# A change to a kernel

A Trainium2 kernel in Tile. Each change is traced through the code before it is run; then its result is given, and at the end why.

## The inputs

From the reference program:

~~~python
D_MODEL = 1024
BATCH = 1
SEQ = 1024
DEPTH = 1
GLA_HEADS = 4
GLA_DK = D_MODEL // 2 // GLA_HEADS
GLA_DV = D_MODEL // GLA_HEADS
GLA_RANK = 16
GLA_GATE_NORM = 16.0
GDN_HEADS = 8
GDN_DK = D_MODEL // GDN_HEADS
GDN_DV = D_MODEL // GDN_HEADS
CONV_K = 4
CHUNK = 64
D_FF = 4 * D_MODEL
EPS = 1e-6
GLA_QK = GLA_HEADS * GLA_DK
GLA_V = GLA_HEADS * GLA_DV
GDN_QK = GDN_HEADS * GDN_DK
GDN_V = GDN_HEADS * GDN_DV
GDN_CONV_DIM = 2 * GDN_QK + GDN_V
IN_WIDTHS = (GLA_QK, GLA_QK, GLA_V, GLA_V, GLA_RANK,
             GDN_CONV_DIM, GDN_V, GDN_HEADS, GDN_HEADS,
             D_MODEL, D_MODEL)
IN_DIM = 2 * GLA_QK + 2 * GLA_V + GLA_RANK + GDN_CONV_DIM + GDN_V + 2 * GDN_HEADS + 2 * D_MODEL
kernel_name = 'hybrid_gla_gdn_gated_merge_block'
_drawn_inputs = setup_inputs
def setup_inputs(seed: int = 0) -> dict:
    key = jax.random.key(seed)
    ks = jax.random.split(key, 24)
    L, D = DEPTH, D_MODEL
    f32 = jnp.float32
    def nrm(k, shape, scale):
        return jax.random.normal(k, shape, f32) * scale
    def gain(k, n):
        return 1.0 + 0.02 * jax.random.normal(k, (L, n), f32)
    dt = jnp.exp(jax.random.uniform(ks[13], (L, GDN_HEADS), f32, np.log(1e-3), np.log(1e-1)))
    return {
        'x': jax.random.normal(ks[0], (BATCH, SEQ, D), f32),
        'c': jax.random.normal(ks[1], (BATCH, D), f32),
        'ada_w': nrm(ks[2], (L, D, 6 * D), D ** -0.5),
        'ada_b': nrm(ks[3], (L, 6 * D), 0.02),
        'pre_mix_w': gain(ks[4], D),
        'post_mix_w': gain(ks[5], D),
        'pre_mlp_w': gain(ks[6], D),
        'post_mlp_w': gain(ks[7], D),
        'w_in': nrm(ks[8], (L, D, IN_DIM), D ** -0.5),
        'gla_w_lr': nrm(ks[9], (L, GLA_RANK, GLA_QK), GLA_RANK ** -0.5),
        'gla_b_lr': nrm(ks[10], (L, GLA_QK), 0.1),
        'gla_onorm_w': gain(ks[11], GLA_DV),
        'gdn_conv_w': nrm(ks[12], (L, CONV_K, GDN_CONV_DIM), CONV_K ** -0.5),
        'gdn_a_log': jnp.log(jax.random.uniform(ks[14], (L, GDN_HEADS), f32, 1.0, 16.0)),
        'gdn_dt_bias': dt + jnp.log(-jnp.expm1(-dt)),
        'gdn_onorm_w': gain(ks[15], GDN_DV),
        'w_branch_gla': nrm(ks[16], (L, GLA_V, D), GLA_V ** -0.5),
        'w_branch_gdn': nrm(ks[17], (L, GDN_V, D), GDN_V ** -0.5),
        'w_out': nrm(ks[18], (L, D, D), D ** -0.5),
        'mlp_w1': nrm(ks[19], (L, D, D_FF), D ** -0.5),
        'mlp_w2': nrm(ks[20], (L, D_FF, D), D_FF ** -0.5),
    }
def setup_inputs(seed=0):
    import zlib
    import numpy as np
    out = dict(_drawn_inputs(seed))
    spreads = {}
    factors = {'pre_mix_w': 3.241,
     'post_mix_w': 4.996,
     'pre_mlp_w': 19.06,
     'post_mlp_w': 24.034,
     'gla_onorm_w': 31.208,
     'gdn_onorm_w': 32.409,
     'gla_b_lr': 3.012}
    for name, (base, spread) in spreads.items():
        noise = np.random.default_rng([zlib.crc32(name.encode()), seed]).standard_normal(out[name].shape)
        drawn = base * np.exp(spread * noise) if base else spread * noise
        out[name] = __import__('jax').numpy.asarray(drawn.astype(out[name].dtype))
    for name, factor in factors.items():
        out[name] = (out[name] * factor).astype(out[name].dtype)
    return out
~~~

## The kernel

This version passes the check below. Parts that the changes do not touch are left out, as marked.

~~~python
from contextlib import ExitStack, nullcontext
import concourse.bass as bass
import concourse.tile as tile
from concourse import mybir
from concourse.masks import make_identity
from concourse._compat import with_exitstack
F32 = mybir.dt.float32
F32R = mybir.dt.float32r
I32 = mybir.dt.int32
U32 = mybir.dt.uint32
AF = mybir.ActivationFunctionType
ALU = mybir.AluOpType
# ... lines 13 to 16 left out
NT = 8
EPS = 1e-6
# ... lines 19 to 21 left out
class InOrder:
    def __init__(self, tc, engine):
        self.tc, self.engine, self.strict, self.last, self.recent = tc, engine, False, None, None
    def __getattr__(self, name):
        fn = getattr(self.engine, name)
# ... lines 27 to 37 left out
def block_kernel(ctx: ExitStack, tc: tile.TileContext, x, c, ada_w, ada_b, pre_mix_w, post_mix_w,
# ... lines 39 to 44 left out
    cp = ctx.enter_context(tc.tile_pool(name="cp", bufs=1))
    sm = ctx.enter_context(tc.tile_pool(name="sm", bufs=3))
# ... lines 47 to 50 left out
    dr = ctx.enter_context(tc.tile_pool(name="dr", bufs=1, space=DRAM))
    V, A, G, T = engines = [InOrder(tc, e) for e in (nc.vector, nc.scalar, nc.gpsimd, nc.tensor)]
    DMA, ST = InOrder(tc, nc.sync), nc.scalar
# ... lines 54 to 58 left out
    def t4(shape=(128, 1024), dt=F32, p="t", tag="w4"):
        return w4.tile(list(shape), dt, tag=tag, name=nm(p), bufs=tag_bufs[tag])
    def pmt():
        return pm.tile([128, 1024], F32, tag="pm", name=nm("pm"))
    def pat(shape=(128, 512)):
        return pa.tile(list(shape), F32, tag="pa", name=nm("pa"))
    def dump(name, src, dst=None):
        if dbg and name in dbg:
            DMA.dma_start(dbg[name] if dst is None else dst(dbg[name]), src)
    def rsqrt(v, n, rt=None):
        if rt:
            r, t = rt
        elif n == 64:
            r, t = t4((128, n), p="rs"), t4((128, n), p="rt")
        else:
            r, t = small(n, "rs"), small(n, "rt")
        V.tensor_scalar(t.bitcast(I32), v.bitcast(I32), 1, None, ALU.logical_shift_right)
        V.tensor_scalar(r.bitcast(I32), t.bitcast(I32), -1.0, float(0x5F3759DF), ALU.mult, ALU.add)
        V.tensor_mul(t, r, r)
        V.tensor_mul(t, t, v)
        V.scalar_tensor_tensor(t, t, -10.0 / 3, t, ALU.add, ALU.mult)
        V.scalar_tensor_tensor(r, t, 5.0, r, ALU.add, ALU.mult)
        V.tensor_mul(t, r, r)
        V.scalar_tensor_tensor(t, t, -27.0 / 1024, v, ALU.mult, ALU.mult)
        last["rs"] = V.scalar_tensor_tensor(r, t, 9.0 / 16, r, ALU.add, ALU.mult).ins
        return r
    def small(n, p="s", bufs=3, dt=F32):
        return sm.tile([128, n], dt, tag=f"{p}{n}", name=nm(p), bufs=bufs)
# ... lines 87 to 93 left out
        A.activation(t, ps, AF.Tanh, scale=0.5)
        for h_ in (slice(0, 512), slice(512, 1024)):
# ... lines 96 to 98 left out
        A.activation(dst, src, AF.Tanh, scale=0.5)
# ... lines 100 to 120 left out
    ident = cp.tile([128, 128], F32, name="ident")
# ... lines 122 to 140 left out
    quad = cp.tile([128, 4, 32], F32, name="quad")
# ... lines 142 to 174 left out
    def x_sq(i):
        A.activation(xT[i], xs[i], AF.Square, accum_out=ssq[:, i:i + 1])
    def x_root(i0, n):
        v = small(n, "xv")
        V.tensor_scalar(v, ssq[:, i0:i0 + n], 1.0 / D, EPS, ALU.mult, ALU.add)
        return rsqrt(v, n)
# ... lines 181 to 183 left out
    def x_tr(i, ds):
        for d in ds:
            T.transpose(banks[d][:, i % 4 * 128:(i % 4 + 1) * 128], xs[i][:, d * 128:(d + 1) * 128], ident)
    def x_copy(E, g, d):
        h_ = slice(g * 512, (g + 1) * 512)
        (A.copy if E is A else V.tensor_copy)(xT[d][:, h_], banks[d])
    accs, pac, pcol = {}, {}, {}
    def ada_pe(p):
        pac[p] = pat()
# ... lines 193 to 196 left out
    def ada_out(p):
        accs[p] = t4((128, 512), p="acc", tag="hd" if p else "w4")
        A.copy(accs[p], pac[p])
    def ada_fin(p):
        pcol[p] = pat()
        for i in range(4):
            T.matmul(pcol[p][:, i:i + 1], accs[p][:, i * 128:(i + 1) * 128], ones[:, 0:1], start=True, stop=True)
    def ada_cols(p):
        d = slice(2 * p, 2 * p + 2)
# ... lines 206 to 210 left out
    def high(p):
        for d in (2 * p, 2 * p + 1):
            hH[d] = t4(dt=F32R, p="hH")
            for c_ in (slice(0, 512), slice(512, 1024)) if d == 0 else (slice(0, 1024),):
                A.activation(hH[d][:, c_], xT[d][:, c_], AF.Identity, scale=am1[:, d:d + 1], bias=sh1[:, d:d + 1])
    def low(p):
        for d in (2 * p, 2 * p + 1):
# ... lines 218 to 221 left out
            dump("hT", hs[d], lambda t, d=d: t[d * 128:(d + 1) * 128, :])
# ... lines 223 to 228 left out
    def warm(ap, n):
        for _ in range(n):
            T.transpose(ap, ident, ident)
    cols, ps, ps2 = pat(), pmt(), pmt()
    banks = [ps[:, 0:512], ps[:, 512:1024], ps2[:, 0:512], ps2[:, 512:1024], pat(), pat(), pat(), None]
# ... lines 234 to 239 left out
    T.transpose(cols[:, :95], vt, ident[:95, :95])
    T.transpose(cols[:, 128:224], cvt, ident[:96, :96])
# ... lines 242 to 249 left out
    blr, gon, don = vcol[:, 88:92], vcol[:, 92:94], vcol[:, 94:95]
# ... lines 251 to 253 left out
    banks[7] = pat()
# ... lines 255 to 267 left out
    ps, ps2 = pmt(), pmt()
    banks = [ps[:, 0:512], ps[:, 512:1024], ps2[:, 0:512], ps2[:, 512:1024], pat(), pat(), None, None]
# ... lines 270 to 282 left out
    A.copy(wk[0][0], raw_k[:, :, 0:128])
    banks[6:8] = [pat(), pat()]
# ... lines 285 to 287 left out
    A.copy(wk[1][0], raw_k[:, :, 128:256])
# ... lines 289 to 294 left out
    def at(dt, fn):
        agenda.append((clock[0] + dt, len(agenda) + uid[0] * 100000, fn))
        agenda.sort(key=lambda e: e[:2])
        uid[0] += 1
    def run_due():
        while agenda and agenda[0][0] <= clock[0]:
            fn = agenda.pop(0)[2]
            with tc.issue_after(last["pe"]):
                fn()
# ... lines 304 to 309 left out
    def conv_w_tile(raw_ap, shape, tag="wt", E=G, src=None):
        wH = t4(shape, F32R, "wH", tag)
        wL = t4(shape, F32R, "wL", tag)
        A.copy(wH, raw_ap)
        if src is None:
            E.tensor_tensor(wL, raw_ap, wH.bitcast(F32), ALU.subtract)
        else:
            A.activation(wL, raw_ap, AF.Copy, scale=-1.0)
# ... lines 318 to 321 left out
    def mm3(ps_ap, wh, wl, xh, xl, first, end):
        T.matmul(ps_ap, wh, xh, start=first, stop=False)
        T.matmul(ps_ap, wh, xl, start=False, stop=False)
        last["pe"] = T.matmul(ps_ap, wl, xh, start=False, stop=end).ins
# ... lines 326 to 336 left out
    def conv_w_later(raw_ap, shape, dh, dl, src=None):
        w = [None, None]
        def high():
            w[0] = t4(shape, F32R, "wH", "wt")
            A.copy(w[0], raw_ap)
        def low():
# ... lines 343 to 345 left out
            else:
                A.activation(w[1], raw_ap, AF.Copy, scale=-1.0)
# ... lines 348 to 351 left out
    def splits():
# ... lines 353 to 355 left out
        first = next(e for e, p_ in enumerate(plan) if p_[1] == C_DQ)
        for e, (w, c0, n, kt, E) in enumerate(plan):
# ... lines 358 to 379 left out
        ps = pmt()
# ... lines 381 to 387 left out
    def first_tiles():
        pk, pl = [pmt(), pmt()], [pat(), pat()]
# ... lines 390 to 392 left out
        def mm(w, d, wlo, hlo, start, stop):
            for hf in range(2):
                hs_ = slice(hf * 512, (hf + 1) * 512)
# ... lines 396 to 418 left out
        for p in range(1, 4):
# ... lines 420 to 426 left out
            if p == 1:
                A.copy(wS[:, :, 0:32], raw_lba)
            for fn in f[1:]:
                fn()
# ... lines 431 to 443 left out
        for hf in range(2):
            A.copy(sb2[:, hf * 512:(hf + 1) * 512], pl[hf][0:64, :])
# ... lines 446 to 474 left out
    def gates_small(sb):
# ... lines 476 to 484 left out
        def g3():
            A.activation(beta, bt, AF.Tanh, scale=0.5)
            V.tensor_scalar(at_, at_, dtb, None, ALU.add)
        def g4():
            A.activation(e, at_, AF.Abs)
            A.activation(e, e, AF.Exp, scale=-1.0)
# ... lines 491 to 517 left out
        def g12():
            z["ps"] = pat()
            for i, src in enumerate((beta, gc, kse)):
                T.transpose(z["ps"][:, i * 64:(i + 1) * 64], src, ident[:64, :64])
        def g13():
            A.activation(gcN, z["ps"][:, 64:128], AF.Copy, scale=-1.0)
            A.activation(beC, z["ps"][:, 64:128], AF.Exp)
            for i, dst in ((0, betaC), (2, ksC)):
                V.tensor_copy(dst, z["ps"][:, i * 64:(i + 1) * 64])
            dump("beta", beta)
            dump("gc", gc)
        for t, fn in ((3, g3), (4, g4), (5, g5), (6, g6), (8, g8), (9, g9), (10, g10), (12, g12), (13, g13),
                      (24, lambda: G.dma_start(decB, dec_d.partition_broadcast(128)))):
            at(t, fn)
# ... lines 532 to 541 left out
        for t, fn in ((32, lr_high), (40, lr_low), (48, wlr_split)):
            at(t, fn)
# ... lines 544 to 549 left out
    def key_copy(h, ps):
        y = t4(p="cv")
        A.activation(y, ps, AF.Copy, scale=ccol[:, 3 * 24 + 8 + h:3 * 24 + 8 + h + 1])
# ... lines 553 to 562 left out
    def r3(t, n=8):
        return t.rearrange("p (t q) -> p t q", t=n)
    def colb(col, n, q=128):
        return col.unsqueeze(2).to_broadcast([col.shape[0], n, q])
    ssK = cp.tile([128, 64], F32, name="ssK")
    QT = 18
    def blocks(dst, src, rows=range(0, 128, 32)):
        for a in rows:
            for b in range(0, 128, 32):
                V.transpose(dst[b:b + 32, :, a:a + 32], src[a:a + 32, :, b:b + 32])
    def token_sums(sq, dst, dt, add=0.0):
        z = {}
        def part(hf):
            if not hf:
                z["t"], z["r"] = t4(p="sqt"), small(32, "sqr", 2)
            h_ = slice(hf * 512, (hf + 1) * 512)
            V.transpose(z["t"][:, h_], sq[:, h_])
            V.reduce_sum(z["r"][:, hf * 16:(hf + 1) * 16], r3(z["t"][:, h_], 16), axis=mybir.AxisListType.X)
        def total():
            ps = pat()
            T.matmul(ps[:, 0:32], quad.rearrange("p a b -> p (a b)"), z["r"], start=True, stop=True)
# ... lines 584 to 593 left out
    def mask_decay(h):
        G.affine_select(out=r3(Dk[h]), in_=r3(Dk[h]), compare_op=ALU.is_ge, fill=-1e30, base=0,
                        pattern=[[0, 8], [1, 128]], channel_multiplier=-1)
    def key_head(h, k, on, tr, sq, ex, gram, times_):
        z = {}
        def transposes(hf):
            z[hf] = pt = pat()
            for i in range(4):
                T.transpose(pt[:, i * 128:(i + 1) * 128], k[:, (hf * 4 + i) * 128:(hf * 4 + i + 1) * 128], ident)
        def squares(hf):
            if not hf:
                z["tok"] = t4(p="ktok")
            pt = z.pop(hf)
            for i in range(4):
                j = hf * 4 + i
                A.activation(z["tok"][:, j * 128:(j + 1) * 128], pt[:, i * 128:(i + 1) * 128], AF.Square,
                             accum_out=ssK[:, h * 8 + j:h * 8 + j + 1])
            A.copy(z["tok"][:, hf * 512:(hf + 1) * 512], pt)
# ... lines 612 to 616 left out
        def grams(hf):
            z["g", hf] = pt = pat()
            for i in range(4):
                kk = k[:, (hf * 4 + i) * 128:(hf * 4 + i + 1) * 128]
                T.matmul(pt[:, i * 128:(i + 1) * 128], kk, kk, start=True, stop=True)
        def times(hf):
            if not hf:
                z["a0"] = t4(p="a0")
            h_ = slice(hf * 512, (hf + 1) * 512)
            V.tensor_mul(z["a0"][:, h_], z.pop(("g", hf)), Dk[h][:, h_])
        def spill():
            Dk.pop(h)
            a3 = r3(z["a0"])
# ... lines 630 to 634 left out
        for hf in range(2):
            on(tr[hf], lambda hf=hf: transposes(hf))
            on(sq[hf], lambda hf=hf: squares(hf))
            on(ex[hf], lambda hf=hf: decays(hf))
            on(gram[hf], lambda hf=hf: grams(hf))
            on(times_[hf], lambda hf=hf: times(hf))
        on(sq[1] + 1, lambda: DMA.dma_start(kt_d[h], z["tok"]))
# ... lines 642 to 646 left out
    def key_norms():
        V.tensor_scalar(ssK, ssK, EPS, None, ALU.add)
        r = rsqrt(ssK, 64)
# ... lines 650 to 655 left out
        ps = pat()
        T.transpose(ps[0:64, 0:128], nbrC, ident)
        T.transpose(ps[0:64, 128:256], beC, ident)
# ... lines 659 to 664 left out
    def solve():
        X = [t4((128, 32, 32), p="X") for _ in range(2)]
        nb = small(64, "nb", bufs=1)
        lo, hi = slice(0, 32), slice(32, 64)
# ... lines 669 to 671 left out
        for e, c_ in enumerate(sides):
# ... lines 673 to 675 left out
        for e, c_ in enumerate(sides):
# ... lines 677 to 696 left out
        A.copy(ut, X[0].rearrange("p a j -> p j a"))
        V.tensor_tensor(vs, X[1], nb[:, hi].unsqueeze(2).to_broadcast([128, 32, 32]), ALU.mult)
        for e, c_ in enumerate(sides):
# ... lines 700 to 712 left out
        def mult(o, l, rhs, g0):
            ps = pat()
            for g in range(4):
                for q in range(4):
                    p_ = slice(32 * q, 32 * q + 32)
                    T.matmul(ps[p_, g * 32:g * 32 + 32], l[p_, g0 + g, :], rhs[p_, g0 + g, :], start=True, stop=True)
            A.copy(o[:, g0:g0 + 4, :], ps[:, 0:128].rearrange("p (g a) -> p g a", g=4))
# ... lines 720 to 732 left out
    od_d = [dr.tile([2, 128, 1024], F32, name=f"od_d{i}") for i in range(4)]
    on_d = [dr.tile([1024], F32, name=f"on_d{h}") for h in range(8)]
    def gdn_head(h, then=None):
        begin = clock[0]
        def on(t, fn):
            at(begin + t - clock[0], fn)
# ... lines 739 to 744 left out
        uw = t4((128, 16, 64), p="uw")
        t11, yn, u22 = uw[0:64, 0:8, :], uw[:, 8:12, :], uw[0:64, 12:16, :]
        DMA.dma_start(u22, ud[1].rearrange("j (t e) i -> e j t i", e=2)[1])
        kT, Dt = t4(p="kT", tag="sl"), t4(p="Dt", tag="hd")
        DMA.dma_start(kT, kT_d[h])
        DMA.dma_start(Dt, Dt_d[h])
        def u1():
            lo, hi = slice(0, 32), slice(32, 64)
            for a_ in (lo, hi):
                for b_ in (lo, hi):
                    V.transpose(t11[b_, :, a_], U[a_, :, b_])
        halves = (slice(64, 128), slice(0, 64))
        def u2():
            py = pat()
            for t in range(NT):
                T.matmul(py[halves[t % 2], t // 2 * 64:t // 2 * 64 + 64], a21[:, t, :], t11[:, t, :], start=True, stop=True)
            on(11, lambda: V.tensor_tensor(yn, r3(py[:, 0:256], 4), colb(nbrX[:, h * 4:h * 4 + 4], 4, 64), ALU.mult))
        def u3():
            pu = [pat(), pat()]
            for t in range(NT):
                rows, cols = halves[t % 2], halves[1 - t % 2]
                T.matmul(pu[t % 2][cols, t // 2 * 64:t // 2 * 64 + 64], yn[rows, t // 2, :],
                         u22[:, t // 2, :] if t % 2 else U[64:128, t, 64:128], start=True, stop=True)
            for e in range(2):
                A.copy(U.rearrange("p (t e) q -> p e t q", e=2)[0:64, e, :, 64:128], r3(pu[e][halves[1 - e], 0:256], 4))
        def conv_silu(ps, ct, t, late=0):
            y, u = t4(p="cv"), {}
            A.activation(y, ps, AF.Copy, scale=ccol[:, 3 * 24 + ct:3 * 24 + ct + 1])
            def tap(s_):
                V.scalar_tensor_tensor(y[:, s_:], ps[:, :S - s_], ccol[:, (3 - s_) * 24 + ct:(3 - s_) * 24 + ct + 1],
                                       y[:, s_:], ALU.mult, ALU.add)
            def tanh():
                u["t"] = t4(p="si")
                A.activation(u["t"], y, AF.Tanh)
            t += late
            for s_ in (1, 2, 3):
                on(t + s_, lambda s_=s_: tap(s_))
            on(t + 4, tanh)
            on(t + 6 - late, lambda: V.scalar_tensor_tensor(y, u["t"], 1.0, y, ALU.add, ALU.mult))
            return y
        on(7, u1)
        on(10, u2)
# ... lines 787 to 793 stand in the diff
            pt = pat()
            for i in range(4):
                sl = slice((hf * 4 + i) * 128, (hf * 4 + i + 1) * 128)
                T.matmul(pt[:, i * 128:(i + 1) * 128], kT[:, sl], q[:, sl], start=True, stop=True)
            on(16 + hf, lambda: V.tensor_mul(z["att"][:, hf * 512:(hf + 1) * 512], pt, Dt[:, hf * 512:(hf + 1) * 512]))
        def squares():
            z["qj"] = t4(p="qj")
            A.activation(z["qj"], q, AF.Square)
        def token_part(hf):
            if not hf:
                z["t"], z["r"] = t4(p="sqt"), small(32, "sqr", 2)
# ... lines 805 to 810 stand in the diff
        ke = t4(p="ke")
        DMA.dma_start(ke, ner_d[h].partition_broadcast(128))
        qd = eg
        on(13, lambda: A.activation(eg, eg, AF.Exp))
        on(13, lambda: V.tensor_tensor(ke, kT, ke, ALU.mult))
        on(15, lambda: att(0))
        on(16, lambda: att(1))
        on(15, squares)
# ... lines 819 to 827 stand in the diff
            pv = c["pv"] = pat()
            T.matmul(pv[:, 0:128], vv[:, sl], ident, start=True, stop=(t == 0), is_transpose=True)
            if t:
                T.matmul(pv[:, 0:128], ke[:, sl], c["st"], start=False, stop=True)
            rs = c["rs"] = sm.tile([128, 128], F32, tag="rs", name=nm("rs"), bufs=2)
            A.activation(rs, pv[:, 0:128], AF.Copy, scale=rbC[:, h * 8 + t:h * 8 + t + 1])
        def c1(t):
            pv = c["pv"][:, 128:256]
            T.matmul(pv, U[:, t, :], c["rs"], start=True, stop=True)
            v2 = c["vn"] = sm.tile([128, 256], F32, tag="gst", name=nm("vn"), bufs=3)
            if t < NT - 1:
                A.activation(v2[:, 0:128], pv, AF.Copy, scale=ksC[:, h * 8 + t:h * 8 + t + 1])
            A.copy(v2[:, 128:256], pv)
        def c2(t):
            sl = slice(t * 128, (t + 1) * 128)
            i, hf, st, vs, vn = t % 4, t // 4, c["st"], c["vn"][:, 0:128], c["vn"][:, 128:256]
            if t < NT - 1:
                pS = c["pv"][:, 256:384]
                T.matmul(pS, ktok[:, sl], vs, start=True, stop=True)
                sn = c["st"] = sm.tile([128, 128], F32, tag="st", name=nm("st"), bufs=3)
                if t:
                    V.scalar_tensor_tensor(sn, st, decB[:, h * 8 + t:h * 8 + t + 1], pS, ALU.mult, ALU.add)
                else:
                    A.copy(sn, pS)
# ... lines 852 to 912 stand in the diff
            h_ = slice(hf * 512, (hf + 1) * 512)
            V.scalar_tensor_tensor(sg[:, h_], sg[:, h_], 1.0, psg[:, h_], ALU.add, ALU.mult)
        if h == 7:
            A.activation(sg, psg, AF.Tanh, scale=0.5)
            gate(0)
            gate(1)
        else:
            on(26, lambda: A.activation(sg, psg, AF.Tanh, scale=0.5))
            on(27, lambda: gate(0))
            on(28, lambda: gate(1))
    smask = [None]
    gatt = []
    gates = {}
    def gla_gate(hh):
        b, m = t4(p="b"), t4(p="zm")
        def lr(hf):
            pz, hs_ = pat(), slice(hf * 512, (hf + 1) * 512)
            T.matmul(pz, wlrS[:, hh * 128:(hh + 1) * 128], lrS[:, hs_], start=True, stop=True)
            A.activation(b[:, hs_], pz, AF.Abs, bias=blr[:, hh:hh + 1])
            V.tensor_scalar(m[:, hs_], pz, blr[:, hh:hh + 1], 0.0, ALU.add, ALU.min)
        def decays():
            A.activation(b, b, AF.Exp, scale=-1.0)
            A.activation(b, b, AF.Ln, bias=1.0)
            G.tensor_tensor(m, m, b, ALU.subtract)
            V.tensor_tensor_scan(b, smask[0], m, 0.0, ALU.mult, ALU.add)
            A.activation(m, b, AF.Exp, scale=1.0 / 16)
            A.activation(b, b, AF.Exp, scale=-1.0 / 16)
            dec = small(16, "gdec")
            V.tensor_copy(dec, m.rearrange("p (t q) -> p t q", q=64)[:, :, 63])
            gates[hh] = m, b, dec
        at(1, lambda: lr(0))
        at(2, lambda: lr(1))
        at(3, decays)
    def gla_head(hh):
        E1, E2, dec = gates.pop(hh)
        psq = dense_b(h_rhs)
        V.scalar_tensor_tensor(E1, psq, 128.0 ** -0.5, E1, ALU.mult, ALU.mult)
        qd = E1
        psk = dense_b(h_rhs)
        V.tensor_mul(E2, psk, E2)
        ki = E2
        ks = t4(p="ks")
        V.tensor_tensor(ks.rearrange("p (t q) -> p t q", q=64), ki.rearrange("p (t q) -> p t q", q=64),
                        colb(dec, 16, 64), ALU.mult)
        at_, d2 = gatt[0], dec.rearrange("p (t e) -> p t e", e=2)
        d12 = small(8, "d12")
        V.tensor_mul(d12, d2[:, :, 0], d2[:, :, 1])
        qH, qL = t4(dt=F32R, p="qd"), t4(dt=F32R, p="qd")
        kst, kstL = t4(dt=F32R, p="kst"), t4(dt=F32R, p="kst")
        atH, atL = t4((128, 8, 128), F32R, p="at"), t4((128, 8, 128), F32R, p="at")
        def scores(hf):
            pt = pat()
            for i in range(4):
                t = hf * 4 + i
                c0, c1 = slice(t * 128, t * 128 + 64), slice(t * 128 + 64, t * 128 + 128)
                T.matmul(pt[0:64, i * 128:i * 128 + 64], ki[:, c0], qd[:, c0], start=True, stop=True)
                T.matmul(pt[0:64, i * 128 + 64:i * 128 + 128], ks[:, c0], qd[:, c1], start=True, stop=True)
                T.matmul(pt[64:128, i * 128 + 64:i * 128 + 128], ki[:, c1], qd[:, c1], start=True, stop=True)
            p3 = r3(pt, 4)
# ... lines 972 to 974 left out
            a_ = slice(hf * 4, hf * 4 + 4)
            A.copy(atH[:, a_], at_[:, a_])
            V.tensor_tensor(atL[:, a_], at_[:, a_], atH[:, a_].bitcast(F32), ALU.subtract)
            if hf:
                qd4 = qd.rearrange("p (t e q) -> p t e q", e=2, q=64)
                ks4 = ks.rearrange("p (t e q) -> p t e q", e=2, q=64)
                G.tensor_tensor(ks4[:, :, 0, :], ks4[:, :, 0, :], colb(d2[:, :, 1], 8, 64), ALU.mult)
                G.tensor_tensor(qd4[:, :, 1, :], qd4[:, :, 1, :], colb(d2[:, :, 0], 8, 64), ALU.mult)
                A.copy(qH, qd)
                V.tensor_tensor(qL, qd, qH.bitcast(F32), ALU.subtract)
        def ktr(hf):
            pt = pat()
            for i in range(4):
                t = hf * 4 + i
                T.transpose(pt[:, i * 128:(i + 1) * 128], ks[:, t * 128:(t + 1) * 128], ident)
            k_ = slice(hf * 512, (hf + 1) * 512)
            A.copy(kst[:, k_], pt)
            V.tensor_tensor(kstL[:, k_], pt, kst[:, k_].bitcast(F32), ALU.subtract)
# ... lines 993 to 998 left out
        for g in range(2):
            ps = pmt()
            vtile, vlow = t4((128, 4, 256), F32R, p="v"), t4((128, 4, 256), F32R, p="v", tag="hd")
            for i in range(4):
                tok = slice((g * 4 + i) * 128, (g * 4 + i + 1) * 128)
# ... lines 1004 to 1011 left out
            A.copy(vtile, r3(ps, 4))
            V.tensor_tensor(vlow, r3(ps, 4), vtile.bitcast(F32), ALU.subtract)
            vts.append((vtile, vlow))
        ob = [t4((128, 4, 256), p="go") for _ in range(2)]
        so = small(8, "gso")
        sts = t4((128, 2, 2, 256), F32R, p="sts")
        c = {"st": None}
        def state(t):
            st, sl = c["st"], slice(t * 128, (t + 1) * 128)
            vh, vl = [v_[:, t % 4, :] for v_ in vts[t // 4]]
            pS = pat()
            mm3(pS[:, :256], kst[:, sl], kstL[:, sl], vh, vl, True, True)
            sn = c["st"] = sm.tile([128, 256], F32, tag="gst", name=nm("gst"), bufs=3)
            if t:
                V.scalar_tensor_tensor(sn, st, d12[:, t:t + 1], pS[:, :256], ALU.mult, ALU.add)
            else:
                V.tensor_copy(sn, pS[:, :256])
            A.copy(sts[:, t % 2, 0], sn)
            V.tensor_tensor(sts[:, t % 2, 1], sn, sts[:, t % 2, 0].bitcast(F32), ALU.subtract)
        def step(t):
            sl = slice(t * 128, (t + 1) * 128)
            vh, vl = [v_[:, t % 4, :] for v_ in vts[t // 4]]
            e = t % 2
            if e == 0:
                c["po"] = pat()
            po = c["po"]
            mm3(po[:, e * 256:(e + 1) * 256], atH[:, t, :], atL[:, t, :], vh, vl, True, t == 0)
            if t:
                sp = sts[:, (t - 1) % 2]
                mm3(po[:, e * 256:(e + 1) * 256], qH[:, sl], qL[:, sl], sp[:, 0], sp[:, 1], False, True)
            if t < NT - 2:
                state(t + 1)
            if e:
                for t_ in (t - 1, t):
                    A.activation(ob[t // 4][:, t_ % 4, :], po[:, (t_ % 2) * 256:(t_ % 2 + 1) * 256], AF.Square,
                                 accum_out=so[:, t_:t_ + 1])
                A.copy(ob[t // 4][:, t % 4 - 1:t % 4 + 1, :], po.rearrange("p (t q) -> p t q", t=2))
            if t == NT - 1:
                V.tensor_scalar(so, so, 1.0 / 256, EPS, ALU.mult, ALU.add)
                r = rsqrt(so, 8)
                for g in range(2):
                    G.tensor_tensor(ob[g], ob[g], colb(r[:, g * 4:g * 4 + 4], 4, 256), ALU.mult)
# ... lines 1054 to 1056 left out
        sg = []
        for psg in dense_n(2, h_rhs):
            sg.append(silu_twice(psg))
            if len(sg) == 1 and hh < 3:
                gla_gate(hh + 1)
        def fin(ft, g, half):
            if not half:
                c["pt"] = t4((128, 512), p="obT")
            pt = c["pt"]
            blocks(r3(pt, 4), ob[g][:, :, ft * 128:(ft + 1) * 128], ((0, 32), (64, 96))[half])
            if not half:
                return
            s_ = sg[ft][:, g * 512:(g + 1) * 512]
            V.scalar_tensor_tensor(s_, pt, gon[:, ft:ft + 1], s_, ALU.mult, ALU.mult)
            if g:
                at(2, lambda: ST.dma_start(oa_d[hh][ft], sg[ft]))
                dump("oaT", sg[ft], lambda t: t[(hh * 2 + ft) * 128:(hh * 2 + ft + 1) * 128, :])
        def fin_pe(ft, g):
            pt, s_ = pat(), sg[ft][:, g * 512:(g + 1) * 512]
            for i in range(4):
                T.transpose(pt[:, i * 128:(i + 1) * 128], ob[g][:, i, ft * 128:(ft + 1) * 128], ident)
            at(1, lambda: V.scalar_tensor_tensor(s_, pt, gon[:, ft:ft + 1], s_, ALU.mult, ALU.mult))
            if g:
                at(3, lambda: A.dma_start(oa_d[hh][ft], sg[ft]))
                dump("oaT", sg[ft], lambda t: t[(hh * 2 + ft) * 128:(hh * 2 + ft + 1) * 128, :])
        if hh < 3:
            for i, dt in enumerate((1, 3, 10, 12, 18, 20, 25, 27)):
                at(dt, lambda i=i: fin(i // 4, i // 2 % 2, i % 2))
# ... lines 1085 to 1088 left out
    def branch_gate():
        for j, ps in enumerate(dense_n(8, h_rhs)):
            s_ = t4(p="sig")
            A.activation(s_, ps, AF.Tanh, scale=0.5)
# ... lines 1093 to 1097 left out
    def ada_rest(n):
        i, k = divmod(n, 8)
        raw = t4(p="araw", tag="sl")
# ... lines 1101 to 1112 left out
    def ada_total(i):
        _, b0, w0, dst = ADA[i]
        acc, bias, z = adat.pop(i), adab[:, b0:b0 + 8], {}
        t, r = t4(p="sqt"), small(32, "asr", 2)
        def part(hf):
            h_ = slice(hf * 512, (hf + 1) * 512)
            with V.behind():
                V.transpose(t[:, h_], acc[:, h_])
                V.reduce_sum(r[:, hf * 16:(hf + 1) * 16], r3(t[:, h_], 16), axis=mybir.AxisListType.X)
        def total():
            z["ps"] = pat()
            T.matmul(z["ps"][:, 0:32], quad.rearrange("p a b -> p (a b)"), r, start=True, stop=True)
        def columns():
            o = small(8, "gcol", 1) if dst is None else dst
            for c in range(4):
                q = slice(32 * c, 32 * c + 32)
                V.tensor_tensor(o[q], z["ps"][q, 0:32].rearrange("p (t c) -> p c t", c=4)[:, c], bias[q], ALU.add)
            if dst is None:
                V.tensor_tensor(o, o, vcol[:, w0:w0 + 8], ALU.mult)
                at(10, lambda: ada_row(i, o))
            elif dst is am2:
                V.scalar_tensor_tensor(am2, am2, 1.0, premlp, ALU.add, ALU.mult)
# ... lines 1135 to 1137 left out
        at(15, columns)
    def ada_row(i, g):
        ps, row = pat(), sm.tile([128, 256], F32, tag="gst", name=nm("grow"), bufs=3)[:, 0:128]
        T.transpose(ps[0:8, 0:128], g, ident)
# ... lines 1142 to 1155 left out
    def on(t, fn):
        at(begin + t - clock[0], fn)
# ... lines 1158 to 1164 left out
    for h, ps in enumerate(dense_n(6, h_rhs), 2):
# ... lines 1166 to 1184 left out
    for j, _ in enumerate(branch_gate()):
# ... lines 1186 to 1190 left out
    gatt.append(t4((128, 8, 128), p="gatt"))
# ... lines 1192 to 1202 left out
    sub, add, mul = ALU.subtract, ALU.add, ALU.mult
    HALF = (slice(0, 512), slice(512, 1024))
    FULL = slice(0, 1024)
# ... lines 1206 to 1212 left out
    def st(t, fn):
        at(stage0[0] + t - clock[0], fn)
    z_ = [[None] * 4 for _ in range(2)]
    class Branch:
# ... lines 1217 to 1247 left out
        def x_cast(self, p, key, kp):
            o = self.xo[p, kp] = [pair_tile("oH", dt=F32R), pair_tile("oL", dt=F32R)]
            A.copy(o[0], self.x[key][kp])
# ... lines 1251 to 1253 left out
        def w_cast(self, p, key, h):
            o = self.wo[p, h] = [t4((128, 4, 256), F32R, "wB", "wt") for _ in range(2)]
            A.copy(o[0], self.q[key][h])
# ... lines 1257 to 1263 left out
        def w_neg(self, p, key, h):
            H, L = self.wo[p, h]
            A.activation(L, H.bitcast(F32), AF.Copy, scale=-1.0)
            G.dma_start(L, self.src(key, h), accum_op=ALU.add)
        def load_s(self, cb, tb, h):
            s_ = self.s[cb, tb, h] = pair_tile("sl", "sl")
            DMA.dma_start(s_, sig_d[self.i][2 * cb + h][:, :, HALF[tb]].rearrange("f p q -> p f q"))
        def product(self, p, ps, start):
            for j in range(4):
                for k in range(4):
                    wH, wL = self.wo[p, j // 2]
                    xH, xL = self.xo[p, k // 2]
                    c_ = slice(j % 2 * 128, j % 2 * 128 + 128)
# ... lines 1277 to 1286 left out
    ga, gd = Branch(0, w_bgla, oa_d), Branch(1, w_bgdn, od_d)
    md = Branch(1, w_in[:, C_MD:C_MD + 1024], h_d)
    def plan_ops(b, t0, rows):
        for t, name, *a in rows:
            st(t0 + t, lambda name=name, a=a: getattr(b, name)(*a))
    def rows_of(r, gated=True):
# ... lines 1293 to 1300 left out
        for (cb, tb), t in (((0, 0), 13), ((1, 0), 37), ((1, 1), 45), ((0, 1), 53)):
            for h in range(2 if gated else 0):
# ... lines 1303 to 1324 left out
    def next_plan(gated):
# ... lines 1326 to 1341 left out
        return rows_of(r, gated)
    def zf(tb, kp):
        return z_[tb][kp]
    def gla_read(p, ps, h):
        pv, u = r2(ps[h]), ga.u
        if p in ("P2", "P6", "P7"):
            y = u[p, h] = pair_tile("U", "hd" if p == "P2" else "w4")
            A.copy(y, pv)
# ... lines 1350 to 1360 left out
    def md_read(p, ps, h):
        pv, u = r2(ps[h]), md.u
        if p in ("P2", "P6", "P7"):
            y = u[p, h] = pair_tile("U", {"P2": "hd", "P6": "sl", "P7": "w4"}[p])
            A.copy(y, pv)
            return
        cb, tb = {"P1": (0, 0), "P4": (1, 0), "P5": (1, 1), "P3": (0, 1)}[p]
        if p == "P4":
            y = pair_tile("U", "hd")
            A.activation(y, pv, AF.Tanh, scale=0.5)
        else:
            y = u.pop(({"P1": "P2", "P5": "P7", "P3": "P6"}[p], h))
            tt(V, y, pv, y, add)
            at(1, lambda: A.activation(y, y, AF.Tanh, scale=0.5))
# ... lines 1375 to 1377 left out
    def gdn_read(p, ps, h):
        pv, u = r2(ps[h]), gd.u
        if p in ("P2", "P6", "P7"):
            y = u[p, h] = pair_tile("U", "hd" if p == "P2" else "w4")
            A.copy(y, pv)
# ... lines 1383 to 1391 left out
        else:
# ... lines 1393 to 1397 left out
            for i in range(2):
                dump("mT", zf(1, 2 * cb + h)[:, i], lambda t, i=i: t[(4 * cb + 2 * h + i) * 128:(4 * cb + 2 * h + i + 1) * 128, HALF[1]])
    def branch(b, read):
        ps = None
# ... lines 1402 to 1428 left out
    def a_cast(p, key, kp):
        wx[p, kp] = [pair_tile("mH", dt=F32R), pair_tile("mL", dt=F32R)]
        A.copy(wx[p, kp][0], aq(key, kp))
    def a_low(p, key, kp):
        tt(V, wx[p, kp][1], aq(key, kp), wx[p, kp][0].bitcast(F32), sub)
    def b_cast(p, key, kp):
        ww[p, kp] = [pair_tile("wO", "wt", F32R) for _ in range(2)]
        A.copy(ww[p, kp][0], bq[key, kp])
    def b_neg(p, key, kp):
        H, L = ww[p, kp]
        A.activation(L, H.bitcast(F32), AF.Copy, scale=-1.0)
# ... lines 1440 to 1444 left out
    def out_plan():
# ... lines 1446 to 1466 left out
        for t, fn, *a in sorted(r, key=lambda e: e[0]):
            st(G0 + 56 + t, lambda fn=fn, a=a: fn(*a))
    def out_product(p, ps, start):
        for j in range(4):
            c_ = slice(j * 128, j * 128 + 128)
# ... lines 1472 to 1495 left out
    st(G0 + 52, lambda: DMA.dma_start(gw1, gw_d[0].partition_broadcast(128)))
# ... lines 1497 to 1502 left out
    def split_op(key, src, kps=(0, 1), tag="w4"):
        for kp in kps:
            H, L = ops[key, kp] = [pair_tile("o" + key, tag, F32R) for _ in range(2)]
            A.copy(H, src[kp])
            tt(V, L, src[kp], H.bitcast(F32), sub)
    va, vb = [small(8, "va") for _ in range(2)], [small(4, "vb") for _ in range(2)]
    Y, xrs, xhs = {}, {}, {}
    def load_x(t):
        xrs[t] = t4(p="xr", tag="sl" if t % 4 < 2 else "w4")
        LD.dma_start(xrs[t], x[t * 128:(t + 1) * 128, :])
    def square(hf, c, j, src):
# ... lines 1514 to 1519 left out
        A.activation(out_, src, AF.Square, accum_out=va[hf][:, 4 * c + j:4 * c + j + 1])
# ... lines 1521 to 1524 left out
    def norm1(hf, a, n):
        v = small(n, "cv")
# ... lines 1527 to 1547 left out
    def turn(hf, a, g):
        pt = pat()
        for i in range(2):
            for e in range(2):
                T.transpose(pt[:, i * 256 + e * 128:i * 256 + e * 128 + 128],
                            xhs[4 * hf + a + e][:, (2 * g + i) * 128:(2 * g + i + 1) * 128], ident)
        if F[hf][g] is None:
            F[hf][g] = pair_tile("F")
        for i in range(2):
            k = 2 * g + i
            A.activation(F[hf][g][:, i, a * 128:(a + 2) * 128], pt[:, i * 256:(i + 1) * 256], AF.Identity,
                         scale=am2[:, k:k + 1], bias=sh2[:, k:k + 1])
# ... lines 1560 to 1592 left out
    def on(t, fn):
        at(base + t - clock[0], fn)
# ... lines 1595 to 1613 left out
        on(t, lambda n=n: load_x(n))
# ... lines 1615 to 1618 left out
        on(t, lambda a=a: (norm1(0, a, 2), residual(0, a, a), residual(0, a + 1, a)))
    for a, t in ((0, 40), (2, 45)):
        on(t, lambda a=a: square2(0, a))
        on(t + 1, lambda a=a: square2(0, a + 1))
    for a, t in ((0, 46), (2, 49)):
        on(t, lambda a=a: norm2(0, a, 2))
# ... lines 1625 to 1634 left out
        on((56, 57, 59, 60)[n], lambda c=c, h=h: [square(1, c, 2 * h + e, Y[1, c, h][:, e]) for e in range(2)])
        on((57, 58, 60, 61)[n], lambda c=c, h=h: weigh(1, c, h))
# ... lines 1637 to 1888 left out
        for j, fn in enumerate(sums_y(g)):
# ... lines 1890 to 1894 left out
    def read(gi, key, i, ps):
        a_, h_ = {"P2": (i, 0), "P5": (4 + i, 1), "P3": (i, 1), "P6": (i, 1), "P7": (4 + i, 1), "P4": (4 + i, 0)}[key]
# ... lines 1897 to 1937 left out
    for n, dt, fn in last_ops():
        due.setdefault(len(seq) + n, []).append((dt, fn))
    for n in range(len(seq)):
        gi, key, c = seq[n]
        grp = GROUPS[gi]
        first, end = c == grp[0], c == grp[-1]
        for dt, fn in due.get(n, ()):
            at(dt, fn)
        at(0, lambda n=n: stage(n, LOADY, load_y))
        at(0, lambda n=n: stage(n, 2, high_y))
        at(1, lambda n=n: stage(n, 2, low_y))
        at(1, lambda n=n: stage(n, 2, high_w))
        at(2, lambda n=n: stage(n, 2, low_w))
        at(3, lambda n=n: stage(n, 3, sum_w))
# ... lines 1952 to 1967 left out
    fin = {}
    def finish(t, ps):
        ya, jk, yg, v2, end = yacc[t], t4(p="jk"), t4(p="yg"), small(3, "fv"), t == NT - 1
        rows = slice(t * 128, (t + 1) * 128)
# ... lines 1972 to 1996 left out
    for t in range(NT):
        hf, to = t // 4, slice(t % 4 * 128, t % 4 * 128 + 128)
        end = t == NT - 1
        ps = [pat() for _ in ENDS] if end else pmt()
# ... lines 2001 to 2036 left out
~~~

## The check

Each version is built for the chip and then run in the instruction-level simulator with its race detector on. The run must end, and the outputs must be finite and agree with the reference within bounds. A version can fail by a data race, a semaphore race, a deadlock, NaN or inf, wrong values, a read of memory that it has not written, or a refusal by the build. The simulator fills memory that was never written with NaN and refuses most reads of bytes that still belong to an earlier tile. Tile gives a tile its slot at its first write; tiles of one tag take their slots in the order in which the code first writes them, while other ready work may be reordered; a deadlock over slots is found when the kernel is built. The race detector takes semaphore waits and drains, with what follows from them, as order. Queue order serves between TensorE's matmuls and transposes, except in the row-tile case below; on another engine it does not order a compute instruction's write after an earlier compute instruction's read, whatever the distance. It also counts as data races, when nothing orders them, two engines on one PSUM bank and 32-partition quadrant, reads included; two matmuls from different row tiles of one tiling mode into one bank and quadrant; and two Pool instructions in which different Q7 cores both read or both write the same 16 partitions, the cores being counted from each operand's start partition. A wait on an engine's compute instruction covers its earlier compute instructions. Most reads of SBUF or PSUM bytes last written under another tensor's name are refused, padding included.

## Change 1, to the kernel above

~~~diff
--- before.py
+++ after.py
@@ -787,7 +787,8 @@
         on(13, u3)
         psq = dense_b(h_rhs)
         q = conv_silu(psq, h, 8)
-        z = {}
+        z, turned = {}, h < 6
+        vq = None if turned else small(8, "vq")
         def att(hf):
             if not hf:
                 z["att"] = t4(p="attT")
@@ -805,6 +806,14 @@
             h_ = slice(hf * 512, (hf + 1) * 512)
             V.transpose(z["t"][:, h_], z["qj"][:, h_])
             V.reduce_sum(z["r"][:, hf * 16:(hf + 1) * 16], r3(z["t"][:, h_], 16), axis=mybir.AxisListType.X)
+        def token_total():
+            ps = pat()
+            T.matmul(ps[:, 0:32], quad.rearrange("p a b -> p (a b)"), z["r"], start=True, stop=True)
+            def columns():
+                for i in range(4):
+                    V.tensor_scalar(vq[32 * i:32 * i + 32],
+                                    ps[32 * i:32 * i + 32, 0:32].rearrange("p (t c) -> p c t", c=4)[:, i], EPS, None, ALU.add)
+            on(33, columns)
         ktok, eg = t4(p="kt", tag="hd"), t4(p="eg")
         DMA.dma_start(ktok, kt_d[h])
         DMA.dma_start(eg, gc_d[h].partition_broadcast(128))
@@ -819,9 +828,11 @@
         on(15, lambda: V.tensor_tensor(qd, q, eg, ALU.mult))
         on(28, lambda: token_part(0))
         on(30, lambda: token_part(1))
+        if not turned:
+            on(32, token_total)
         psv = dense_b(h_rhs)
         vv = conv_silu(psv, 16 + h, 16, 1)
-        so = small(32, "so", 2)
+        so = small(32, "so", 1) if turned else small(8, "so", 2)
         c = {"st": None}
         def c0(t):
             sl = slice(t * 128, (t + 1) * 128)
@@ -852,61 +863,89 @@
             if i == 0:
                 c["po"] = pat()
             po = c["po"]
-            T.matmul(po[:, i * 128:(i + 1) * 128], vn, z["att"][:, sl], start=True, stop=(t == 0))
-            if t:
-                T.matmul(po[:, i * 128:(i + 1) * 128], st, qd[:, sl], start=False, stop=True)
+            for j, (l, r) in enumerate(((vn, z["att"][:, sl]), (st, qd[:, sl]))[:1 + min(t, 1)]):
+                l, r = (l, r) if turned else (r, l)
+                T.matmul(po[:, i * 128:(i + 1) * 128], l, r, start=j == 0, stop=j == min(t, 1))
             if i == 3:
-                on(47 + late if hf else 35, lambda: results(hf, po))
+                on(47 + late if hf else 35, lambda: (outs if turned else results)(hf, po))
         late, end = (7, 27) if h == 6 else (0, 0)
         f_ = end + {6: 5, 7: 6}.get(h, 0)
         def results(hf, po):
             if not hf:
                 c["ob"] = t4(p="ob")
+            for t in range(hf * 4, hf * 4 + 4):
+                A.activation(c["ob"][:, t * 128:(t + 1) * 128], po[:, t % 4 * 128:(t % 4 + 1) * 128], AF.Square,
+                             accum_out=so[:, t:t + 1])
             A.copy(c["ob"][:, hf * 512:(hf + 1) * 512], po)
+        def norm():
+            V.tensor_scalar(so, so, 1.0 / 128, None, ALU.mult)
+            V.scalar_tensor_tensor(so, vq, 128.0 * EPS, so, ALU.mult, ALU.add)
+            c["rf"] = rsqrt(so, 8)
+        def scale():
+            V.tensor_tensor(r3(c["ob"]), r3(c["ob"]), colb(c["rf"], 8), ALU.mult)
+        def fin(hf):
+            pt, h_ = pat(), slice(hf * 512, (hf + 1) * 512)
+            for i in range(4):
+                t = hf * 4 + i
+                T.transpose(pt[:, i * 128:(i + 1) * 128], c["ob"][:, t * 128:(t + 1) * 128], ident)
+            on(53 + f_ + hf, lambda: V.scalar_tensor_tensor(sg[:, h_], pt, don, sg[:, h_], ALU.mult, ALU.mult))
             if hf:
+                on(56 + f_, lambda: (DMA if h == 7 else A).dma_start(od_d[h // 2][h % 2], sg))
+                dump("odT", sg, lambda t: t[h * 128:(h + 1) * 128, :])
+        def outs(hf, po):
+            if not hf:
+                c["ob"] = t4(p="ob")
+            A.copy(c["ob"][:, hf * 512:(hf + 1) * 512], po)
+        def half_squares(hf):
+            if not hf:
                 c["sq"] = t4(p="sqo")
-                A.activation(c["sq"], c["ob"], AF.Square)
-        def turn(hf):
+            h_ = slice(hf * 512, (hf + 1) * 512)
+            A.activation(c["sq"][:, h_], c["ob"][:, h_], AF.Square)
+        def sums(hf):
             if not hf:
                 c["t"] = t4(p="sqt")
             h_ = slice(hf * 512, (hf + 1) * 512)
             V.transpose(c["t"][:, h_], c["sq"][:, h_])
-        def sums(hf):
-            h_ = slice(hf * 512, (hf + 1) * 512)
             V.reduce_sum(so[:, hf * 16:(hf + 1) * 16], r3(c["t"][:, h_], 16), axis=mybir.AxisListType.X)
-        def norm():
-            b = t4(p="sog")
+        def groups():
+            g = c["g"] = [c["t"][0:32, i * 32:(i + 1) * 32] for i in range(6)]
             V.tensor_scalar(z["r"], z["r"], 128.0 * EPS, 32.0 * EPS * EPS, ALU.mult, ALU.add)
             V.scalar_tensor_tensor(so, so, 1.0 / 128, z["r"], ALU.mult, ALU.add)
-            g = [b[0:32, i * 32:(i + 1) * 32] for i in range(6)]
             for i in range(3):
                 V.tensor_copy(g[i], so[32 * i + 32:32 * i + 64, :])
             V.tensor_add(g[0], g[0], so[0:32, :])
             V.tensor_add(g[1], g[1], g[2])
             V.tensor_add(g[0], g[0], g[1])
+        def roots():
+            g = c["g"]
             V.transpose(g[5], rsqrt(g[0], 32, g[3:5]))
             DMA.dma_start(on_d[h].rearrange("(b i) -> b i", i=32), g[5])
         def rows():
             c["row"] = t4(p="row")
             DMA.dma_start(c["row"], on_d[h].partition_broadcast(128))
-        def scale():
+        def gated():
             V.scalar_tensor_tensor(sg, c["ob"], don, sg, ALU.mult, ALU.mult)
-        def fin():
+        def times():
             V.tensor_mul(sg, sg, c["row"])
-            on(f_ + 63, lambda: (DMA if h == 7 else A).dma_start(od_d[h // 2][h % 2], sg))
+            on(74, lambda: A.dma_start(od_d[h // 2][h % 2], sg))
             dump("odT", sg, lambda t: t[h * 128:(h + 1) * 128, :])
+        def last_on(t, fn):
+            on(t, lambda: at(0, fn))
         for t in range(NT):
             on(24 + 3 * t, lambda t=t: c0(t))
             on(25 + 3 * t, lambda t=t: c1(t))
             on(26 + 3 * t, lambda t=t: c2(t))
         if then:
             then()
-        for t, fn in enumerate((lambda: turn(0), lambda: sums(0), lambda: turn(1), lambda: sums(1))):
-            on(49 + late + t, fn)
-        on(53 + end, norm)
-        on(55 + end, scale)
-        on(57 + end, rows)
-        on(62 + f_, fin)
+        if turned:
+            for t, fn in ((48, lambda: half_squares(0)), (50, lambda: half_squares(1)), (53, lambda: sums(0)),
+                          (56, lambda: sums(1)), (58, gated), (59, groups), (62, roots), (66, rows), (71, times)):
+                last_on(t, fn)
+        else:
+            on(48 + end, norm)
+            on(50 + end, scale)
+            on(52 + f_, lambda: fin(0))
+            on(53 + f_, lambda: fin(1))
         psg = dense_b(h_rhs)
         sg = t4(p="si")
         def gate(hf):
~~~

### Trace

1. The diff, in order.
   - `turned = h < 6`; `vq` is a new [128,8] tile in `sm` for heads 6 and 7 only.
   - `token_total` adds one `pat()` bank, a matmul with `quad` and four VectorE writes into `vq`, at 32 and 33.
   - `so` becomes [128,32] with one buffer (tag `so32`), or [128,8] with two (tag `so8`).
   - `c2` swaps the two matmul operands for heads 6 and 7.
   - `results`, `norm`, `scale`, `fin` serve heads 6 and 7. `outs`, `half_squares`, `sums`, `gated`, `groups`, `roots`, `rows`, `times` serve heads 0 to 5 at later ticks. The `sog` tile goes, and its slices now lie in `c["t"]`.

2. Are the `c2` loop and its flags right? At t=0 the slice is `[:1 + 0]`, so one pair runs with start=True and stop=True; `st` is None but is sliced away. At t=3 and t=7 two pairs run: j=0 with start, j=1 with stop. Columns are i*128 in one bank. A later start clears bits of finished groups only, and their data stays. For head 2, lhsT=`vn` [key token, dv] and rhs=att [key token, query] give [dv, query], as before. For head 6, lhsT=att and rhs=`vn` give [query, dv], and lhsT=`qd` [dk, query] with rhs=`st` [dk, dv] gives the same layout. The two halves of the sum agree.

3. Is `vq` in that layout? `token_part` leaves r[32a+i, b] = the sum over 32 channels for token 32b+i. Four groups must be summed and repeated over the quadrants; the filling of `quad` is left out, but `token_sums` applies the same matmul. Then ps[32c+i, b] belongs to token 32b+i. Token t*128+32c+i has b=4t+c, which is column t of `"p (t c) -> p c t"` at index c. The loop over i=0..3 writes all 128 rows and 8 columns of `vq`, by tick 33. `norm` reads it at 48 (head 7) or 75 (head 6). Written before read.

4. Is the scale the same? Old: the sum over four groups of so/128 + r*128*EPS + 32*EPS*EPS, that is S/128 + 128*EPS*(Q+EPS). New: `vq` = Q+EPS, then `128.0 * EPS` times it plus S/128. Equal.

5. `so` in `results`: Square over po[:, t%4 block] accumulates over dv for each token row into so[:, t], t=0..3 at 35 and t=4..7 at 47 or 54. All eight columns are written before `norm`. Each Square writes `ob` and the copy then overwrites it with `po`. Both are ScalarE writes on tracked tiles, and Tile records that write-after-write dependency. `po` is read by one engine after its matmuls, and no new engine meets it.

6. `scale` multiplies ob viewed [128,8,128] by rf broadcast [128,8,128], with tokens on partitions. `fin` transposes block t into pt[dv, token], and VectorE multiplies by `don` per dv and by `sg[:, h_]`. It has one PSUM tensor input and one SBUF one, which is legal. Head 7: fin at 58 and 59, multiplies at 59 and 60, store at 62. Head 6: 84, 85; 85, 86; 88. `sg` was gated by 28 at the latest. The store follows both halves.

7. Turned heads: outs(0) at 35, outs(1) at 47. half_squares at 48 and 50 each read their own half of `ob`. sums(0) at 53 and sums(1) at 56 fill `so` columns 0-15 and 16-31. `gated` at 58 reads `ob`, `groups` at 59, `roots` at 62, `rows` at 66, `times` at 71, store at 74. `last_on` binds fn as a parameter, so no loop variable leaks. An entry added with at(0) inside `run_due` has time equal to the clock and is popped in the same while loop.

8. Do the six slices in `c["t"]` hurt the sums? `groups` comes after both `reduce_sum` calls in code, both read `c["t"]`, and its writes lie in partitions 0-31, columns 0-191 of the same tensor. Tile sees write after read on that tile. `g[3:5]` are the r and t of `rsqrt`, g[0] the value, g[5] the transpose target; none is read before it is written. The two-input adds all start in quadrant 0. The DRAM write of `on_d[h]` at 62 precedes its broadcast read at 66, under tracked tiles.

9. Can `so32` with one buffer close a cycle? A slot is taken at first write, not at the call. The ticks passed to `conv_silu` (8 and 16) point to about 24 ticks per head. Head h writes at 53 and last reads at 59; head h+1 first writes at 24+53=77. All uses of the old tile come earlier in code, so one buffer serves.

10. `sqr32` has two buffers: head h's `z["r"]` is now read at 59, and head h+2 first writes at 48+28=76. Also closed.

11. Slots of `w4`: `tag_bufs` is left out, so only demand can be compared. Old, tick 12 of a head: uw, q, ke, eg, si; from the previous head att, ke, eg, vv, sg, ob; from the one before sg and row: 13. New at that tick: the same with `sqt` for `row`: 13. New tick 8: uw, q, ke, eg, five older ones, then ob, sq, t, sg: 13. New tick 18: qj, att, ke, eg, vv; att, ke, eg, vv, sg, ob; sg and row: 13. Tick 21 looks like 14, but c0(7) at 45 of the previous head was queued first and frees vv and ke before the new tanh tile. The peak does not rise in this count. Head 6 and head 7 drop sq, sqt, sog and row, while ob lives 3 or 4 ticks longer and sg ends 7 earlier.

12. PSUM: `token_total` holds one `pat` for one tick beside `po` and `pv`. The two `fin` banks hold one tick each, at B+82..83 for head 7 and B+84..85 for head 6, counted from head 6's begin. Each reader is queued one tick later and depends on nothing behind it. The `pa` count is left out, and so are the fillers around those ticks.

13. Space in `sm`: `so32` drops 128 bytes, `so8` adds 64, `vq8` adds 96, so +32 bytes per partition. `rs8` and `rt8` exist already through `gla_head`. The total cannot be formed.

14. Weighing: layout, scale, first writes and store order all close. The riskiest new access is `groups` overwriting `c["t"]` after the sums, closed by the `reduce_sum` in `sums(1)` at 56 before `groups` at 59 on one tracked tile. What remains is slot deadlock or 32 bytes of space, both resting on unseen numbers. The forecast is a pass.

Verdict before the run: it passes the check (chance of passing: 80 in 100).

### Result

The version passed the check. It also gave the right result on a Trainium2 chip.

## Why change 1 passed

A near version deadlocked:

~~~text
DeadlockException: Deadlock detected!
Tile so2141_8474 (needed by I-8797, InstActivation from kernel.py::29) is waiting for a slot of tag 'so8' of pool 'sm' (bufs=1); all of that tag's slots are held by so1977_8051.
If the tiles on a line above must be live at the same time, raise bufs= for their tag or give some of them another tag.
  line 2072, in kernel: with _tile.TileContext(nc) as tc:
~~~

From that version to this one:

~~~diff
--- before.py
+++ after.py
@@ -833,5 +833,5 @@
         psv = dense_b(h_rhs)
         vv = conv_silu(psv, 16 + h, 16, 1)
-        so = small(32 if turned else 8, "so", 1)
+        so = small(32, "so", 1) if turned else small(8, "so", 2)
         c = {"st": None}
         def c0(t):
~~~

The easiest place to break is the small statistics tile of the two untransposed heads, `small(8, "so", 2)`. With `turned = h < 6`, only heads 6 and 7 take it.

In head 6, `results` first writes it through `accum_out=so[:, t:t + 1]` at tick 35. Its last reads are in `norm`, at `48 + end` = 75, because `end` is 27 for `h == 6`. Head 7's `results(0)` runs at its own tick 35. With heads about 24 ticks apart (inferred from the `conv_silu` ticks), that is tick 59 of head 6, so both tiles are live at once. They overlap for any spacing under 40.

The near version had one buffer. Its message says an `InstActivation` needing `so2141_8474` waits for tag `so8`, held by `so1977_8051`. In the printed code only heads 6 and 7 take that tag, so these are head 7's Square and head 6's tile. The release needs head 6's `norm`, which the code places later. Slots are taken in code order, and `InOrder` holds ScalarE and VectorE to code order too, so head 6's `norm` stays behind work that waits for head 7's Square, and the wait never ends. The slot rule comes from Tile's stated slot behaviour and the message. Two buffers suit exactly two users.

Heads 0 to 5 can keep `small(32, "so", 1)`: the last read is in `groups` at 59 (`roots` reads only the slices of `c["t"]`), before the next head's first write at about 77.

The trace in hindsight. The forecast was right, but the deciding risk was never tested. Step 9 traced only `so32`; for `so8`, step 13 merely counted 64 bytes.

Step 14 is too broad where it says of slot deadlock and space "both resting on unseen numbers": that holds for `w4`, `pa` and the space, but not for `so8`. The `so8` count is printed as 2, and the lifetimes are printed too: head 6 holds its tile from 35 to 75, and head 7 first writes at about 59. Two slots are needed.

Steps 2, 4 and 5 carried the values, and the result bears them out. The pass also settles the doubts over `w4`, PSUM slots and the 32 bytes of step 13. Steps 3, 11 and 12 leaned on left-out lines: the filling of `quad`, `tag_bufs` and the `pa` count.

To carry over. When a change gives some heads a new small-tile tag and delays one head's read by an offset such as `end`, compare each head's first write with the previous head's last read for every tag, not only the one whose buffer count fell.
